# A change to a kernel

A Trainium2 kernel in raw Bass. Each change is traced through the code before it is run; then its result is given, and at the end why.

## The inputs

From the reference program:

~~~python
D_MODEL = 1024
BATCH = 1
SEQ = 512
DEPTH = 1
HEAD_DIM = 64
BLK = 128
A_GROUPS = ((128, 1), (512, 4), (2048, 16))
A_HEADS = 4
B_Q_HEADS = 8
B_KV_HEADS = 2
B_WINDOW = 128
C_HEADS = 4
N_BRANCH = 3
NUM_BUCKETS = 32
MAX_DISTANCE = max(w for w, _ in A_GROUPS)
D_FF = 4 * D_MODEL
CONV_WIDTH = 3
EPS = 1e-6
A_WIDTH = A_HEADS * HEAD_DIM
B_WIDTH = B_Q_HEADS * HEAD_DIM
C_WIDTH = C_HEADS * HEAD_DIM
B_GROUP = B_Q_HEADS // B_KV_HEADS
N_A_GROUP_HEADS = len(A_GROUPS) * A_HEADS
N_BIAS_HEADS = N_A_GROUP_HEADS + B_Q_HEADS
A_QKV_COLS = 3 * N_A_GROUP_HEADS * HEAD_DIM
B_Q_COLS = B_WIDTH
B_KV_COLS = 2 * B_KV_HEADS * HEAD_DIM
C_QKV_COLS = 3 * C_WIDTH
GATE_COLS = N_BRANCH * D_MODEL
OFF_B_Q = A_QKV_COLS
OFF_B_KV = OFF_B_Q + B_Q_COLS
OFF_C = OFF_B_KV + B_KV_COLS
OFF_GATE = OFF_C + C_QKV_COLS
IN_COLS = OFF_GATE + GATE_COLS
SCALE = HEAD_DIM ** -0.5
DEPTH_2 = 2
N_META = 16
CHUNK = 128
D_MIX = D_MODEL
RET_HEADS = 4
RET_DK = 128
RET_DV = 128
RET_THETA = 10000.0
def setup_inputs(seed=0):
    out = dict(first_inputs(seed))
    for name, value in second_inputs(seed + 1).items():
        if name != "x":
            out[name + "_2"] = value
    return out
def setup_inputs(seed=0):
    import zlib
    import numpy as np
    out = dict(_drawn_inputs(seed))
    spreads = {}
    factors = {'sinks': 4.407, 'diff_lambda_k1_2': 6.89, 'diff_lambda_k2_2': 8.0}
    for name, (base, spread) in spreads.items():
        noise = np.random.default_rng([zlib.crc32(name.encode()), seed]).standard_normal(out[name].shape)
        drawn = base * np.exp(spread * noise) if base else spread * noise
        out[name] = __import__('jax').numpy.asarray(drawn.astype(out[name].dtype))
    for name, factor in factors.items():
        out[name] = (out[name] * factor).astype(out[name].dtype)
    return out
~~~

## The kernel

This version passes the check below. Parts that the changes do not touch are left out, as marked.

~~~python
import math
from contextlib import ExitStack
import numpy as np
import concourse.bass as bass
from concourse import mybir
F32 = mybir.dt.float32
F32R = mybir.dt.float32r
ACT = mybir.ActivationFunctionType
ALU = mybir.AluOpType
AX = mybir.AxisListType
P = 128
DM = 1024
KT = DM // P
SEQ = 512
META = 16
T1, T2 = SEQ, SEQ + META
# ... lines 17 to 24 left out
FF1_HALF = FF1_TILES // 2
# ... lines 26 to 29 left out
LAYERS = 2
FF2_TILES = 2816 // P
KH = KT // 2
BLK = KH * P
PLAIN = 3
N_WIN = FF2_TILES - PLAIN
RQ, RK, DQ, DK, RV, DV, RG = 0, 4, 8, 12, 16, 20, 24
N_MIX = 28
RET_HEADS = DIFF_HEADS = 4
U_QKV = 0
U_MERGE = U_QKV + N_QKV
U_OUT1 = U_MERGE + 4 * KT
# ... lines 42 to 48 left out
G_OUT1 = 0
# ... lines 50 to 55 left out
def _columns(sizes):
    at, out = 0, {}
# ... lines 58 to 77 left out
def program(nc, x_d, meta_d, stream_d, params_d, const1_d, const2_d, bias_lhs_d, bias_rhs_d, scratch, out_d):
    ctx = ExitStack()
    with ctx:
        def alloc(stack, name, shape, dt=F32):
            return stack.enter_context(nc.sbuf_tensor(name, shape, dt))
        def sem(name):
            return ctx.enter_context(nc.semaphore(name))
# ... lines 85 to 89 left out
        w_raw = alloc(ctx, "w_raw", [P, 2, KT * P])
        w_hi = alloc(ctx, "w_hi", [P, 2, KT * P], F32R)
        w_lo = alloc(ctx, "w_lo", [P, 2, KT * P], F32R)
        tmp = alloc(ctx, "tmp", [P, 4, T2])
        norm_work = alloc(ctx, "norm_work", [P, 2 * T2])
        sumsq, std = norm_work[:, 0:T2], norm_work[:, T2:2 * T2]
# ... lines 96 to 101 left out
        m_small = alloc(ctx, "m_small", [META, 3, 2 * DIFF_HEADS])
        bn = alloc(ctx, "bn", [P, 2, NBLK + 1, 6])
# ... lines 104 to 109 stand in the diff
        gate_half = alloc(ctx, "gate_half", [P, 3, KT])
        a_neg = alloc(ctx, "a_neg", [P, NBLK, A_HEADS])
# ... lines 112 to 120 left out
        ident, ones, eps = par("ident"), par("ones"), par("eps")
# ... lines 122 to 134 left out
        with ExitStack() as s:
# ... lines 136 to 140 left out
            with ExitStack() as t:
                y_merge = alloc(t, "y_merge", [P, KT, SEQ])
# ... lines 143 to 164 left out
        with ExitStack() as s:
# ... lines 166 to 170 left out
            s1_raw = alloc(s, "s1_raw", [P, 2, BLK])
            s3_raw = alloc(s, "s3_raw", [P, 2, BLK])
# ... lines 173 to 200 left out
        ps = ctx.enter_context(nc.psum_tensor("ps", [P, 8, 512], F32))
        w_arrived = [sem("w_arrived0"), sem("w_arrived1")]
        hi_done, lo_done = sem("hi_done"), sem("lo_done")
        unit_done = sem("unit_done")
        slot_free = [sem("slot_free0"), sem("slot_free1")]
        gain_in, small_in, meta_in, x_again = sem("gain_in"), sem("small_in"), sem("meta_in"), sem("x_again")
# ... lines 207 to 209 left out
        bias_out, bias_ready = sem("bias_out"), sem("bias_ready")
        lam_dot, lam_exp = sem("lam_dot"), sem("lam_exp")
# ... lines 212 to 218 stand in the diff
        oa_read, ob_read, oc_read = sem("oa_read"), sem("ob_read"), sem("oc_read")
        tb1_done, tb1_read = sem("tb1_done"), sem("tb1_read")
# ... lines 221 to 241 left out
        sc_done, sd_done, st_done, state_done = sem("sc_done"), sem("sd_done"), sem("st_done"), sem("state_done")
        ro_done, bn_done, r_rstd_done, rn_done = sem("ro_done"), sem("bn_done"), sem("r_rstd_done"), sem("rn_done")
# ... lines 244 to 251 stand in the diff
        y_out, y_sent = sem("y_out"), [sem(f"y_sent{k}") for k in range(4)]
        def wait(eng, s, value):
            if not (isinstance(value, int) and value <= 0):
                eng.wait_ge(s, value)
        def at(i):
            return slice(i, i + 1) if isinstance(i, int) else bass.ds(i, 1)
        def tile(t, i, n):
            return t[:, at(i), 0:n].rearrange("p a n -> p (a n)")
        def halves(ap, n):
            return ap.rearrange("p (a n) -> p a n", a=1 if n == T1 else 2)
        def bank(b, n):
            return ps[:, b:b + 1, 0:T1] if n == T1 else ps[:, b:b + 2, 0:T2 // 2]
# ... lines 264 to 270 stand in the diff
                  + [("B", u, b) for u in range(2) for b in range(NBLK)])
        N1 = len(units1)
# ... lines 273 to 304 left out
        def blocks1(n):
            kind, _, b = units1[n]
# ... lines 307 to 313 left out
        def neg_max1(n):
            kind, _, b = units1[n]
            return {"A": a_neg[:, b, :], "D": od_r[:, b, :, HD + 1], "B": stat[:, 8 + 4 * (n % 2):12 + 4 * (n % 2)]}[kind]
        def row_sum1(n, k):
            kind, _, b = units1[n]
# ... lines 319 to 339 left out
        HALF = T2 // 2
# ... lines 341 to 360 left out
        def ffn2_base(which, L):
            return (U_B2 // 2 + UNITS_LAYER // 2 * L + which * (UNITS_FF2 + N_MIX + KT) // 2,
                    G_B2 // 2 + GROUPS_LAYER // 2 * L + which * (GROUPS_FF2 + KT) // 2,
                    FF1_TILES + FF2_TILES * (2 * L + which))
        def ffn2_tokens(which, L):
            return T1 if (which, L) == (1, LAYERS - 1) else T2
# ... lines 367 to 370 left out
        LO = {"s1": 1, "w1": 2, "w22": 3, "s2": 4, "s4": 5, "s3": 6}
        PRODUCT = {"s1": 1, "w11": 2, "w12": 3, "w22": 4, "s2": 5, "s4": 6, "s3": 7}
        COPY = {"s1": 1, "w11": 2, "w22": 3, "s2": 4}
        def win_first(which, L):
            return N_WIN * (2 * L + which)
        def landed(which, L, i, q):
            return 16 * ((N_WIN // 2 + (1 - q)) * (2 * L + which) + i + 1)
        def win_pairs(eng, body):
            with eng.Fori(0, N_WIN // 2) as i:
                for q in range(2):
                    body(2 * i + q, i, q)
# ... lines 382 to 385 left out
        def win_copies(n):
            hn = n // 2
            return h_spare[:, 0:KH, hn:2 * hn]
        def ffn2_banks(which, L):
            return (0, 2) if (which, L) == (0, 0) else (2, 0)
# ... lines 391 to 397 left out
        def _(sp):
            def send(i):
                for s in range(2):
                    wait(sp, lo_done, 2 * i + s - 1)
                    sp.dma_start(w_raw[:, s, :], stream_d[at(2 * i + s), :, :].rearrange("a p n -> (a p) n")
                                 ).then_inc(w_arrived[s], 16)
            for p in range(N_JOBS1):
                wait(sp, lo_done, p - 1)
                sp.dma_start(w_raw[:, p % 2, :], stream_d[stream1(p), :, :]).then_inc(w_arrived[p % 2], 16)
# ... lines 407 to 433 stand in the diff
                u0 = mix_base(L)[0]
                with sp.Fori(first, u0) as i:
                    send(i)
                for p in range(N_MIX):
                    sp.wait_ge(lo_done, 2 * u0 + p - 1)
                    sp.dma_start(w_raw[:, p % 2, :], stream_d[2 * u0 + order[p], :, :]).then_inc(w_arrived[p % 2], 16)
                first = ffn2_loads(1, L, u0 + N_MIX // 2)
            with sp.Fori(first, N_STREAM // 2) as i:
                send(i)
            for s in range(2):
                sp.wait_ge(w_arrived[s], 16 * (N_STREAM // 2))
            for k in range(KT):
                sp.wait_ge(y_out, k + 1)
                sp.dma_start(out_d[k, :, :], tmp[:, k % 4, 0:SEQ]).then_inc(y_sent[k % 4], 16)
# ... lines 448 to 450 left out
        def _(pool):
# ... lines 452 to 476 left out
            pool.memset(power[:, :], -0.5)
            def inverse_root(out, mean_square, done):
# ... lines 479 to 485 stand in the diff
                    if k == "m":
                        pool.wait_ge(odm_read, L + 1)
                        inverse_root(m_small[:, 2, 0:4], m_small[:, 2, 4:8], m_rstd_done)
                    else:
                        pool.wait_ge(od_read, ND * L + 4 * k + 4)
                        inverse_root(d_rstd[:, k % 2, :], d_ssq[:, k % 2, :], d_rstd_done)
# ... lines 492 to 497 stand in the diff
                act.wait_ge(w_arrived[s], 16 * half + 16)
# ... lines 499 to 504 stand in the diff
                    act.wait_ge(sq_read, KT * (q + 1))
                nc.scalar.activation(halves(std[:, 0:n], n), bank(4, n), ACT.Sqrt, bias=eps,
                                     scale=1.0 / DM).then_inc(std_done, 1)
            def h_upper(q, k, gain_at, n):
                nc.scalar.activation(h_hi[:, at(k), 0:n].rearrange("p a n -> p (a n)"), tile(xT, k, n), ACT.Identity,
                                     scale=par("gain")[:, at(gain_at * KT + k)]
                                     ).then_inc(h_hi_done, 1)
            def h_upper_burst(q, k, gain_at, n):
                h_upper(q, k, gain_at, n)
                wait(act, sq_read, KT * q + k - 1)
                nc.scalar.activation(tmp[:, 2 + k % 2, 0:n], xT[:, k, 0:n], ACT.Square).then_inc(sq_tile, 1)
# ... lines 516 to 541 left out
            def turned(n):
                s = n % 2
                for j, blocks in enumerate(t_batches(n)):
                    act.wait_ge(t_done, batch_at[n] + j + 1)
                    first, k = blocks[0][1], len(blocks)
# ... lines 547 to 549 left out
            def row_out(n):
                kind, _, b = units1[n]
# ... lines 552 to 566 left out
            def b_back(n):
                _, u, b = units1[n]
                act.wait_ge(tb1_done, n - NAD + 1)
                nc.scalar.activation(xT[:, 2 + 2 * u:4 + 2 * u, P * b:P * (b + 1)][:, :, ::-1],
                                     ps[:, tb1_bank(n), 0:2 * P].rearrange("p (c n) -> p c n", n=P), ACT.Copy).then_inc(tb1_read, 1)
            def v_copy(p):
                t, b0 = slot_vt[p]
                act.wait_ge(vt_done, list(slot_vt).index(p) + 1)
                nc.scalar.activation(qkv[:, t, :], ps[:, b0, :], ACT.Copy).then_inc(vt_read, 1)
            def c_exps(c):
# ... lines 577 to 579 left out
                nc.scalar.activation(soft, logit[:, s, :], ACT.Abs)
                act.drain()
# ... lines 582 to 587 stand in the diff
                nc.scalar.activation(logit[:, s, :], logit[:, s, :], ACT.Exp).then_inc(wts_done, 1)
            def c_out(c):
                lo, s = HD * (c % 2), c % 2
                act.wait_ge(co_done, c + 1)
                nc.scalar.activation(xT[lo:lo + HD, 6 + c // 2, 0:SEQ], ps[lo:lo + HD, 3 * s, :], ACT.Copy).then_inc(oc_read, 1)
            def o_upper(t):
# ... lines 594 to 599 left out
                nc.scalar.activation(o_hi[:, t, :], xT[:, t, 0:SEQ], ACT.Copy).then_inc(oh_done, 1)
            def gate_tanh(p):
                _, m, n = jobs1[p]
# ... lines 603 to 608 left out
            for p in range(2, N_JOBS1):
# ... lines 610 to 635 left out
                    o_upper(t)
                if jobs1[p][0] == "branch":
# ... lines 638 to 648 stand in the diff
                h_upper_burst(1, k, 2, T1)
            stat_root(2, T1, 1)
            for part in range(2):
                u0 = U_FF1 + UNITS_FF1_HALF * part
                with act.Fori(0, FF1_HALF) as j:
                    jj = FF1_HALF * part + j
                    for s in range(2):
                        split_hi(*following(u0 // 2 + j, s))
                        act.wait_ge(slot_free[s], (G_FF1 + GROUPS_FF1_HALF * part) // 2 + j + 1)
                        nc.scalar.activation(cv[:, s, :], u_pad[:, s, 2:], ACT.Identity,
                                             scale=conv[:, at(jj + FF1_TILES * s), 2],
                                             bias=conv[:, at(jj + FF1_TILES * s), 3]).then_inc(tap_done, 1)
                    act.wait_ge(conv_done, 2 * jj + 1)
                    nc.scalar.activation(tmp[:, 0, 0:SEQ], cv[:, 0, :], ACT.Gelu_apprx_tanh).then_inc(gelu_done, 1)
                    act.wait_ge(a_tmp, jj + 1)
                    nc.scalar.activation(tile(f1_hi, j, SEQ), tmp[:, 1, 0:SEQ], ACT.Copy).then_inc(ah_done, 1)
                with act.Fori(0, KT) as m:
                    for s in range(2):
# ... lines 667 to 682 stand in the diff
                n_tok = ffn2_tokens(which, L)
                hn, E0, z = n_tok // 2, win_first(which, L), 2 * L + which
                copies = win_copies(n_tok)
                def silu(j):
                    act.wait_ge(slot_free[0], g0 + j + 1)
                    nc.scalar.activation(tmp[:, 0, 0:n_tok], tmp[:, 0, 0:n_tok], ACT.Silu).then_inc(silu_done, 1)
# ... lines 689 to 696 stand in the diff
                    nc.scalar.activation(w_hi[:, 0, :], w_raw[:, q, :], ACT.Copy).then_inc(win_hi, 1)
                def w22_upper(i, q):
                    act.wait_ge(w22_in[q], landed(which, L, i, q))
                    nc.scalar.activation(w_hi[:, 1, 0:BLK], tmp[:, 2 + q, 0:BLK], ACT.Copy).then_inc(win_hi, 1)
                def s2_upper(E):
                    act.wait_ge(win_sum, E + 1)
                    nc.scalar.activation(w_hi[:, 1, BLK:], s2_raw, ACT.Copy).then_inc(win_hi, 1)
# ... lines 704 to 709 stand in the diff
                def copy_out(bank_no, slot, scale=1.0):
                    nc.scalar.activation(copies[:, slot, :], ps[:, bank_no, 0:hn], ACT.Copy, scale=scale).then_inc(copied, 1)
                def f_upper(k):
                    if k >= PLAIN:
                        act.wait_ge(f_done, E0 + k - PLAIN + 1)
                    nc.scalar.activation(f2_hi[:, k, 0:n_tok], f2[:, k, 0:n_tok], ACT.Copy).then_inc(ah_done, 1)
                def win_pair(e, i, q):
                    E, (by, bx, _, bz) = E0 + e, win_banks(q)
                    ni, nq = next_place(i, q)
# ... lines 719 to 725 stand in the diff
                    w1_upper(ni, nq)
                    after(E, "w22")
                    copy_out(bz, 2)
                    w22_upper(ni, nq)
                    after(E, "s2")
# ... lines 731 to 737 left out
                def down_upper(s):
                    act.wait_ge(w_arrived[s], 16 * (u0 + FF2_TILES) + 16)
                    nc.scalar.activation(w_hi[:, s, :], w_raw[:, s, :], ACT.Copy).then_inc(hi_done, 1)
                def last_pair():
                    e = N_WIN - 1
                    E, (by, bx, _, bz) = E0 + e, win_banks(0)
                    act.sem_inc(hi_done, 2 * N_WIN)
                    after(E, "s1")
                    act.wait_ge(slot_free[1], g0 + PLAIN + e)
# ... lines 747 to 749 left out
                    after(E, "w11")
# ... lines 751 to 760 stand in the diff
                    copy_out(bx, 1)
                    down_upper(1)
                    for k in range(7, 9):
# ... lines 764 to 770 stand in the diff
                t_upper(0, t1_hi)
                t_upper(1, t3_hi)
                silu(1)
# ... lines 774 to 780 stand in the diff
                act.wait_ge(unit_done, 2 * u0 + 6)
                w22_upper(0, 0)
                s2_upper(E0)
                s4_upper()
                s3_upper(0, 0)
                win_pairs(act, win_pair)
                last_pair()
                q = 3 + 3 * L + 2 * which
                def down_tile(i, s, first=False):
# ... lines 790 to 798 left out
                    if (which, L) != (1, LAYERS - 1):
                        act.wait_ge(slot_free[s], g0 + FF2_TILES + i + 1)
                        h_upper(q, 2 * i + s, q + 2, T2)
                down_tile(0, 0, first=True)
                down_tile(0, 1)
                with act.Fori(1, KT // 2) as i:
# ... lines 805 to 811 stand in the diff
                n_out = mixed_tokens(L)
                def swap(p, part):
# ... lines 814 to 816 left out
                    cols, step = slice(HALF * part, end), 32 if t >= DQ else 64
                    if p and not part:
                        act.wait_ge(half_a, (N_MIX - 1) * L + p)
                    else:
                        act.wait_ge(unit_done, 2 * u0 + p + 1)
# ... lines 822 to 946 left out
                def out_pair(i):
                    for s in range(2):
                        split_hi(*following(u0 + i, s))
                        act.wait_ge(slot_free[s], g0 + i - N_MIX // 2 + 1)
# ... lines 951 to 957 stand in the diff
                mixer(L)
                ffn2(1, L)
        @block.vector
        def _(dve):
            V = nc.vector
            def split_lo(half, s):
                dve.wait_ge(hi_done, 2 * half + s + 1)
                V.tensor_tensor(w_lo[:, s, :], w_raw[:, s, :], w_hi[:, s, :].bitcast(F32), ALU.subtract
                                ).then_inc(lo_done, 1)
# ... lines 967 to 970 left out
            def h_lower(q, k, gain_at, n):
                dve.wait_ge(h_hi_done, KT * q + k + 1)
                V.scalar_tensor_tensor(h_lo[:, at(k), 0:n].rearrange("p a n -> p (a n)"), tile(xT, k, n),
                                       par("gain")[:, at(gain_at * KT + k)],
                                       h_hi[:, at(k), 0:n].rearrange("p a n -> p (a n)").bitcast(F32),
                                       ALU.mult, ALU.subtract).then_inc(h_lo_done, 1)
            def add_square(src, n, inc=None):
                V.tensor_tensor(tmp[:, 3, 0:n], src, src, ALU.mult)
                dve.drain()
                last = V.tensor_tensor(sumsq[:, 0:n], sumsq[:, 0:n], tmp[:, 3, 0:n], ALU.add)
                if inc is not None:
                    last.then_inc(inc, 1)
            def new_x(q, k, x, n, last=False):
                dve.drain()
                V.tensor_tensor(tmp[:, 3, 0:n], x, x, ALU.mult)
# ... lines 986 to 992 stand in the diff
                        V.scalar_tensor_tensor(tmp[:, k % 2, 0:SEQ], y[:, k, :], gain[:, at(y_gain), k],
# ... lines 994 to 1061 left out
            def c_logits(c):
# ... lines 1063 to 1066 left out
                for kb in range(NBLK):
                    bk, col, nq, place = c_place(kb)
# ... lines 1069 to 1115 left out
            def c_rest(c):
                s = c % 2
                dve.wait_ge(cum_done, c + 1)
                for kb in range(NBLK):
                    bk, col, nq, place = c_place(kb)
# ... lines 1121 to 1168 left out
                if jobs1[p][0] == "branch":
                    merged_lower(jobs1[p][1])
# ... lines 1171 to 1183 stand in the diff
            stat_inverse(2, T1)
            for part in range(2):
                u0 = U_FF1 + UNITS_FF1_HALF * part
                g0 = G_FF1 + GROUPS_FF1_HALF * part
                with dve.Fori(0, FF1_HALF) as j:
                    jj = FF1_HALF * part + j
                    for s in range(2):
                        dve.wait_ge(unit_done, u0 + 2 * j + s + 1)
                        V.tensor_tensor(u_pad[:, s, 2:], ps[:, 2 * s, :], rstd[:, 0:SEQ], ALU.mult
                                        ).then_inc(slot_free[s], 1)
# ... lines 1194 to 1198 left out
                        V.scalar_tensor_tensor(cv[:, s, :], u_pad[:, s, 0:SEQ], conv[:, at(jj + FF1_TILES * s), 0],
                                               cv[:, s, :], ALU.mult, ALU.add).then_inc(conv_done, 1)
                    dve.drain()
                    dve.wait_ge(gelu_done, jj + 1)
                    V.tensor_tensor(tmp[:, 1, 0:SEQ], tmp[:, 0, 0:SEQ], cv[:, 1, :], ALU.mult).then_inc(a_tmp, 1)
                    dve.wait_ge(ah_done, jj + 1)
                    V.tensor_tensor(tile(f1_lo, j, SEQ), tmp[:, 1, 0:SEQ], tile(f1_hi, j, SEQ).bitcast(F32),
                                    ALU.subtract).then_inc(al_done, 1)
                if part == 1:
                    V.memset(sumsq[:, :], 0.0)
                with dve.Fori(0, KT // 2) as i:
# ... lines 1210 to 1216 stand in the diff
                            V.tensor_copy(y, ps[:, 2 * s, :]).then_inc(slot_free[s], 1)
# ... lines 1218 to 1240 stand in the diff
            dve.wait_ge(meta_in, 16)
            add_normed(y_ffn, 3, 2, 4, T2)
# ... lines 1243 to 1245 left out
            def ffn2(which, L):
                u0, g0, a0 = ffn2_base(which, L)
                at_bank = ffn2_banks(which, L)
                n_tok, last = ffn2_tokens(which, L), (which, L) == (1, LAYERS - 1)
                hn, E0, z = n_tok // 2, win_first(which, L), 2 * L + which
# ... lines 1251 to 1253 left out
                def plain_gate(j):
                    dve.drain()
                    dve.wait_ge(unit_done, 2 * (u0 + j) + 1)
                    V.tensor_tensor(halves(gate_, n_tok), bank(at_bank[0], n_tok), r, ALU.mult).then_inc(slot_free[0], 1)
                def plain_up(j):
                    dve.wait_ge(unit_done, 2 * (u0 + j) + 2)
                    dve.wait_ge(silu_done, a0 - FF1_TILES + j + 1)
                    V.tensor_tensor(halves(f2[:, j, 0:n_tok], n_tok), bank(at_bank[1], n_tok), halves(gate_, n_tok), ALU.mult
                                    ).then_inc(slot_free[1], 1)
                def t_lower(n, hi, lo):
# ... lines 1264 to 1276 stand in the diff
                def lower(E, name, lo, raw, hi):
                    dve.wait_ge(win_hi, 6 * E + LO[name])
                    V.tensor_tensor(lo, raw, hi.bitcast(F32), ALU.subtract).then_inc(win_lo, 1)
                def s1_lower(E, q):
                    lower(E, "s1", wx_lo[:, 0, :], s1_raw[:, q, :], wx_hi[:, 0, :])
# ... lines 1282 to 1328 left out
                def last_pair():
# ... lines 1330 to 1332 left out
                    dve.sem_inc(lo_done, 2 * N_WIN)
# ... lines 1334 to 1341 left out
                    split_lo(u0 + FF2_TILES, 1)
                    gate_right(E, 0)
                    for k in range(7, 9):
                        f_lower(k)
# ... lines 1346 to 1352 stand in the diff
                plain_gate(1)
                split_lo(*following(u0 + 1, 0))
# ... lines 1355 to 1357 left out
                split_lo(*following(u0 + 1, 1))
# ... lines 1359 to 1368 left out
                s3_lower(E0, 0)
                win_pairs(dve, win_pair)
                last_pair()
                V.memset(sumsq[:, :], 0.0)
                q = 3 + 3 * L + 2 * which
                def down_tile(i, s, first=False):
# ... lines 1375 to 1383 stand in the diff
                    dve.wait_ge(unit_done, 2 * (u0 + FF2_TILES) + 6 * i + 3 * s + 3)
                    x = tile(xT, 2 * i + s, n_tok)
                    y = tmp[:, 2, 0:n_tok]
                    V.tensor_tensor(halves(y, n_tok), bank(at_bank[s], n_tok), r, ALU.mult)
# ... lines 1388 to 1400 stand in the diff
            def mixer(L):
                dve.drain()
                dve.sem_inc(sumsq_done, 1)
                stat_inverse(q + 2, n_tok)
            def mixer(L):
                u0, g0 = mix_base(L)
# ... lines 1407 to 1432 left out
                def gate(p):
# ... lines 1434 to 1634 left out
                r_lower(3)
                V.memset(sumsq[:, :], 0.0)
# ... lines 1637 to 1651 stand in the diff
                ffn2(0, L)
                mixer(L)
                ffn2(1, L)
            for k in range(KT):
                wait(dve, y_sent[k % 4], 16 * (k // 4))
                V.scalar_tensor_tensor(tmp[:, k % 4, 0:SEQ], xT[:, k, 0:SEQ], gain[:, N_GAINS - 1, k:k + 1],
                                       rstd[:, 0:SEQ], ALU.mult, ALU.mult).then_inc(y_out, 1)
        @block.tensor
        def _(pe):
            T = nc.tensor
            def unit(half, s, out, x_hi, x_lo, ks, n, start=True, stop=True, step=None):
                pe.wait_ge(lo_done, 2 * half + s + 1)
                for j, k in enumerate(ks):
                    if step is not None:
                        step(k)
                    for r, (w, x) in enumerate(((w_hi, x_hi), (w_hi, x_lo), (w_lo, x_hi))):
                        for p, c0, c1 in parts(n):
                            last = T.matmul(out[:, p, :], w[:, s, j * P:(j + 1) * P], x[:, k, c0:c1],
                                            start=start and j == 0 and r == 0,
                                            stop=stop and j == len(ks) - 1 and r == 2)
                last.then_inc(unit_done, 1)
            def sum_features(r, n):
                pe.wait_ge(sumsq_done, streamed_sums(r))
                for p, c0, c1 in parts(n):
                    last = T.matmul(bank(4, n)[:, p, :], ones, sumsq[:, c0:c1], start=True, stop=True)
                last.then_inc(stat_ps, 1)
            def carry():
                pe.sem_inc(carried, 1)
# ... lines 1680 to 1686 stand in the diff
                def step(k):
                    if k:
                        square(k - 1)
                    pe.wait_ge(h_lo_done, KT * q + k + 1)
                return step, lambda: square(KT - 1)
            def streamed(q, r, n):
# ... lines 1693 to 1698 stand in the diff
            unit(0, 0, bank(6, T1), h_hi, h_lo, range(KT), T1, step=step)
            rest()
            unit(0, 1, bank(7, T1), h_hi, h_lo, range(KT), T1)
# ... lines 1702 to 1762 left out
            def c_products(p, c):
# ... lines 1764 to 1766 left out
                for kb in range(NBLK):
                    bk, col, nq, _ = c_place(kb)
# ... lines 1769 to 1809 left out
            def c_sums(c):
# ... lines 1811 to 1813 left out
                for kb in range(NBLK):
                    bk, col, nq, place = c_place(kb)
                    last = T.matmul(ps[:, 3 * s + bk, col:col + nq], tri, soft[:, place:place + nq],
                                    start=True, stop=kb == NBLK - 1)
                    for later in range(kb + 1, NBLK):
                        _, _, nl, pl = c_place(later)
# ... lines 1820 to 1822 left out
            def c_values(c):
# ... lines 1824 to 1826 left out
                for kb in range(NBLK):
                    _, _, nq, place = c_place(kb)
# ... lines 1829 to 1869 left out
            for part in range(2):
# ... lines 1871 to 1876 left out
                if part == 0:
                    step, rest = burst(1, 2, T1)
# ... lines 1879 to 1893 left out
            def first_pair(u0, g0, n, at_bank, step, rest=None):
                pe.wait_ge(slot_free[0], g0)
                unit(u0, 0, bank(at_bank[0], n), h_hi, h_lo, range(KT), n, step=step)
                if rest is not None:
                    rest()
                pe.wait_ge(slot_free[1], g0)
                unit(u0, 1, bank(at_bank[1], n), h_hi, h_lo, range(KT), n)
            def ffn2(which, L):
                u0, g0, a0 = ffn2_base(which, L)
                at_bank = ffn2_banks(which, L)
                n_tok = ffn2_tokens(which, L)
                def up_pair(j):
                    for s in range(2):
# ... lines 1907 to 1913 stand in the diff
                left, right = slice(0, hn), slice(hn, 2 * hn)
                def product(E, lo_at, out, w_up, w_low, x_up, x_low, k0, cols, start=True, stop=True, shared=False):
                    pe.wait_ge(win_lo, 6 * E + lo_at)
                    for j in range(KH):
# ... lines 1918 to 1940 left out
                def down_tile(i, s, first=False):
# ... lines 1942 to 1945 left out
                    for n in range(3):
                        c, ks = 3 * s + n, range(KT * n, min(KT * (n + 1), FF2_TILES))
# ... lines 1948 to 1956 left out
            def mixer(L):
                u0, g0 = mix_base(L)
# ... lines 1959 to 2199 left out
                with pe.Fori(i0 + 1, (N_MIX + KT) // 2) as i:
                    for s in range(2):
                        pe.wait_ge(slot_free[s], g0 + i - i0)
                        out_part(i, s, [4, 5, 6, 7, 0, 1, 2, 3], first=True, last_part=True)
            step, rest = burst(2, 4, T2)
# ... lines 2205 to 2211 stand in the diff
            sum_features(4 + 3 * LAYERS, T1)
def bucket(dist):
# ... lines 2214 to 2259 left out
def kernel(**inp):
# ... lines 2261 to 2277 left out
    gate = tiles(w_in, off_gate + np.arange(3 * DM)).transpose(1, 0, 2, 3).reshape(3, KT, KT, P, P)
# ... lines 2279 to 2283 left out
    up = tiles(a["w_up"][0], np.arange(2 * FF1_TILES * P)).transpose(1, 0, 2, 3)
    up = up.reshape(2, FF1_TILES, KT, P, P).transpose(1, 0, 2, 3, 4)
    down = tiles(a["w_down"][0], np.arange(DM))
# ... lines 2287 to 2357 left out
~~~

## The check

Each version is built for the chip and then run in the instruction-level simulator with its race detector on. The run must end, and the outputs must be finite and agree with the reference within bounds. A version can fail by a data race, a semaphore race, a deadlock, NaN or inf, wrong values, a read of memory that it has not written, or a refusal by the build. The simulator fills memory that was never written with NaN and refuses most reads of bytes that still belong to an earlier tile.

## Change 1, to the kernel above

~~~diff
--- before.py
+++ after.py
@@ -104,6 +104,7 @@
         mv = alloc(ctx, "mv", [P, 2, NBLK + 1, 2])
         r_rstd = alloc(ctx, "r_rstd", [P, 2, NBLK + 1])
         power = alloc(ctx, "power", [P, NBLK + 1])
+        warm = alloc(ctx, "warm", [P, 2])
         neg_lam = alloc(ctx, "neg_lam", [P, LAYERS])
         subw = alloc(ctx, "subw", [P, LAYERS])
         gn_half = alloc(ctx, "gn_half", [P, LAYERS * 4])
@@ -212,7 +213,6 @@
         sumsq_done, stat_ps, std_done = sem("sumsq_done"), sem("stat_ps"), sem("std_done")
         x_new, h_hi_done, h_lo_done = sem("x_new"), sem("h_hi_done"), sem("h_lo_done")
         sq_tile, sq_read = sem("sq_tile"), sem("sq_read")
-        ysq_read = sem("ysq_read")
         px1_free, vt_done, vt_read = sem("px1_free"), sem("vt_done"), sem("vt_read")
         s_done, l_done, p_done = sem("s_done"), sem("l_done"), sem("p_done")
         t_done, t_read, o_done = sem("t_done"), sem("t_read"), sem("o_done")
@@ -244,8 +244,8 @@
         rb_done, ry_done, rh_done, rl_done = sem("rb_done"), sem("ry_done"), sem("rh_done"), sem("rl_done")
         carried = sem("carried")
         wg_in, w22_in = [sem("wg_in0"), sem("wg_in1")], [sem("w22_in0"), sem("w22_in1")]
-        s1_base = [sem("s1_base0"), sem("s1_base1")]
-        s1_sum = sem("s1_sum")
+        s1_base, s1_in = [sem("s1_base0"), sem("s1_base1")], [sem("s1_in0"), sem("s1_in1")]
+        s3_base, s3_in = [sem("s3_base0"), sem("s3_base1")], [sem("s3_in0"), sem("s3_in1")]
         win_sum, win_hi, win_lo = sem("win_sum"), sem("win_hi"), sem("win_lo")
         product_done, copied, f_done = sem("product_done"), sem("copied"), sem("f_done")
         hf_done, t_sum, t_hi_done, t_lo_done = sem("hf_done"), sem("t_sum"), sem("t_hi_done"), sem("t_lo_done")
@@ -264,7 +264,7 @@
         def parts(n):
             return [(0, 0, T1)] if n == T1 else [(0, 0, T2 // 2), (1, T2 // 2, T2)]
         def streamed_sums(r):
-            return 1 if isinstance(r, int) and r == 1 else 2 if isinstance(r, int) and r == 3 else r - 2
+            return KT * (1 if isinstance(r, int) and r == 1 else 2 if isinstance(r, int) and r == 3 else r - 2)
         def following(half, s):
             return half + 1, s
         units1 = ([("A", 0, b) for b in range(NBLK)] + [("D", 0, r) for r in range(4)]
@@ -407,27 +407,34 @@
             def win_load(which, L, e, i, q, first=False):
                 unit, E = 2 * (ffn2_base(which, L)[0] + PLAIN + e), win_first(which, L) + e
                 gate, up = (stream_d[at(unit + n), :, :].rearrange("a p n -> (a p) n") for n in range(2))
-                if first:
-                    sp.wait_ge(lo_done, unit - 1 - q)
-                else:
+                if not first:
                     sp.wait_ge(win_lo, 6 * (E - 2) + LO["w22"])
-                sp.dma_start(w_raw[:, q, :], gate).then_inc(wg_in[q], 16)
+                    sp.dma_start(w_raw[:, q, :], gate).then_inc(wg_in[q], 16)
+                sp.dma_start(s1_raw[:, q, :], up[:, BLK:]).then_inc(s1_base[q], 16)
                 sp.dma_start(tmp[:, 2 + q, 0:BLK], up[:, BLK:]).then_inc(w22_in[q], 16)
-                sp.dma_start(s1_raw[:, q, :], up[:, 0:BLK]).then_inc(s1_base[q], 16)
+                if not first:
+                    sp.wait_ge(win_lo, 6 * (E - 2) + LO["s3"])
+                sp.dma_start(s3_raw[:, q, :], gate[:, 0:BLK]).then_inc(s3_base[q], 16)
             def ffn2_loads(which, L, first):
                 u0 = ffn2_base(which, L)[0]
                 with sp.Fori(first, u0 + PLAIN) as i:
                     send(i)
                 for q in range(2):
                     win_load(which, L, q, 0, q, first=True)
+                for q in range(2):
+                    gate = 2 * (u0 + PLAIN + q)
+                    sp.wait_ge(lo_done, 2 * (u0 + PLAIN) - 1 + q)
+                    sp.dma_start(w_raw[:, q, :], stream_d[gate, :, :]).then_inc(wg_in[q], 16)
                 with sp.Fori(1, N_WIN // 2) as i:
                     for q in range(2):
                         win_load(which, L, 2 * i + q, i, q)
                 win_load(which, L, N_WIN - 1, N_WIN // 2, 0)
-                sp.wait_ge(lo_done, 2 * (u0 + FF2_TILES) - 1)
+                down = 2 * (u0 + FF2_TILES)
                 for s in range(2):
+                    sp.wait_ge(win_lo, 6 * (win_first(which, L) + N_WIN - 1 - s) + LO["w1"])
                     sp.sem_inc(w_arrived[s], 16 * N_WIN)
-                return u0 + FF2_TILES
+                    sp.dma_start(w_raw[:, s, :], stream_d[down + s, :, :]).then_inc(w_arrived[s], 16)
+                return u0 + FF2_TILES + 1
             first = N_JOBS1 // 2
             for L in range(LAYERS):
                 first = ffn2_loads(0, L, first)
@@ -479,7 +486,23 @@
                 nc.gpsimd.tensor_scalar(out, mean_square, EPS, None, ALU.add)
                 pool.drain()
                 nc.gpsimd.tensor_tensor(out, out, power[0:out.shape[0], 0:out.shape[1]], ALU.pow).then_inc(done, 1)
+            def win_add(which, L, e, i, q):
+                unit = 2 * (ffn2_base(which, L)[0] + PLAIN + e)
+                w21 = stream_d[at(unit + 1), :, 0:BLK].rearrange("a p n -> (a p) n")
+                pool.wait_ge(s1_base[q], landed(which, L, i, q))
+                pool.sem_inc(carried, 1)
+                pool.dma_start(s1_raw[:, q, :], w21, accum_op=ALU.add).then_inc(s1_in[q], 16)
+                pool.wait_ge(s3_base[q], landed(which, L, i, q))
+                pool.sem_inc(carried, 1)
+                pool.dma_start(s3_raw[:, q, :], w21, accum_op=ALU.add).then_inc(s3_in[q], 16)
+            def ffn2_sums(which, L):
+                win_pairs(pool, lambda e, i, q: win_add(which, L, e, i, q))
+                win_add(which, L, N_WIN - 1, N_WIN // 2, 0)
             for L in range(LAYERS):
+                ffn2_sums(0, L)
+                pool.wait_ge(small_in, 16)
+                pool.drain()
+                inverse_root(warm[:, 0:1], eps, carried)
                 for k in (0, 1, "m", 2, 3):
                     if k == "m" and L == LAYERS - 1:
                         continue
@@ -492,6 +515,7 @@
                 for h in range(RET_HEADS):
                     pool.wait_ge(bn_done, 4 * L + h + 1)
                     inverse_root(r_rstd[:, h % 2, :], mv[:, h % 2, :, 1], r_rstd_done)
+                ffn2_sums(1, L)
         @block.scalar
         def _(act):
             def split_hi(half, s):
@@ -499,6 +523,7 @@
                 wait(act, unit_done, 2 * half + s - 1)
                 nc.scalar.activation(w_hi[:, s, :], w_raw[:, s, :], ACT.Copy).then_inc(hi_done, 1)
             def stat_root(r, n, q=None):
+                nc.scalar.activation(warm[:, 1:2], eps, ACT.Sqrt)
                 if q is None:
                     act.wait_ge(stat_ps, streamed_sums(r))
                 else:
@@ -582,6 +607,7 @@
                 nc.scalar.activation(soft, soft, ACT.Exp, scale=-1.0)
                 act.drain()
                 nc.scalar.activation(soft, soft, ACT.Ln, bias=1.0).then_inc(cp_done, 1)
+                nc.scalar.activation(warm[:, 1:2], eps, ACT.Exp)
             def c_weights(c):
                 s = c % 2
                 act.wait_ge(cum_read, c + 1)
@@ -638,11 +664,11 @@
                     merged_upper(jobs1[p][1])
             with act.Fori(0, KT // 2) as i:
                 for s in range(2):
+                    act.wait_ge(unit_done, U_OUT1 + 2 * i + s + 1)
+                    act.wait_ge(sumsq_done, 2 * i + s)
+                    nc.scalar.activation(tmp[:, 2 + s, 0:SEQ], ps[:, 2 * s, :], ACT.Square).then_inc(sq_tile, 1)
+                    nc.scalar.activation(tile(y_merge, 2 * i + s, SEQ), ps[:, 2 * s, :], ACT.Copy).then_inc(slot_free[s], 1)
                     split_hi(*following(U_OUT1 // 2 + i, s))
-                    act.wait_ge(unit_done, U_OUT1 + 2 * i + s + 1)
-                    nc.scalar.activation(tile(y_merge, 2 * i + s, SEQ), ps[:, 2 * s, :], ACT.Copy)
-                    act.wait_ge(ysq_read, 2 * i + s)
-                    nc.scalar.activation(tmp[:, 2 + s, 0:SEQ], ps[:, 2 * s, :], ACT.Square).then_inc(slot_free[s], 1)
             stat_root(1, T1)
             for k in range(KT):
                 act.wait_ge(x_new, k + 1)
@@ -667,16 +693,16 @@
                         split_hi(*following(u0 // 2 + FF1_HALF + m, s))
             stat_root(3, T1)
             act.wait_ge(meta_in, 16)
-            def plain_h(which, L):
+            def plain_h(which, L, ks):
                 n_tok = ffn2_tokens(which, L)
                 act.wait_ge(unit_done, 2 * ffn2_base(which, L)[0])
-                for k in range(KT):
+                for k in ks:
                     nc.scalar.activation(f2[:, PLAIN + k, 0:n_tok], xT[:, k, 0:n_tok], ACT.Identity,
                                          scale=gain[:, 4 + 3 * L + 2 * which, k:k + 1]).then_inc(hf_done, 1)
             for k in range(KT):
                 act.wait_ge(x_new, KT + k + 1)
                 h_upper_burst(2, k, 4, T2)
-            plain_h(0, 0)
+            plain_h(0, 0, range(KH))
             stat_root(4, T2, 2)
             def ffn2(which, L):
                 u0, g0, a0 = ffn2_base(which, L)
@@ -689,8 +715,8 @@
                 def t_upper(n, dst):
                     act.wait_ge(t_sum, 4 * z + n + 1)
                     nc.scalar.activation(dst[:, :, 0:hn], f2_sums(n, hn), ACT.Copy).then_inc(t_hi_done, 1)
-                def s1_upper(E, q):
-                    act.wait_ge(s1_sum, E + 1)
+                def s1_upper(i, q):
+                    act.wait_ge(s1_in[q], landed(which, L, i, q))
                     nc.scalar.activation(wx_hi[:, 0, :], s1_raw[:, q, :], ACT.Copy).then_inc(win_hi, 1)
                 def w1_upper(i, q):
                     act.wait_ge(wg_in[q], landed(which, L, i, q))
@@ -704,6 +730,7 @@
                 def s4_upper():
                     nc.scalar.activation(wx_hi[:, 1, :], s4_raw, ACT.Copy).then_inc(win_hi, 1)
                 def s3_upper(i, q):
+                    act.wait_ge(s3_in[q], landed(which, L, i, q))
                     nc.scalar.activation(wx_hi[:, 2, :], s3_raw[:, q, :], ACT.Copy).then_inc(win_hi, 1)
                 def after(E, product):
                     act.wait_ge(product_done, 7 * E + PRODUCT[product])
@@ -719,7 +746,7 @@
                     after(E, "s1")
                     act.wait_ge(slot_free[1], g0 + PLAIN + e)
                     copy_out(by, 3, -1.0)
-                    s1_upper(E + 1, nq)
+                    s1_upper(ni, nq)
                     after(E, "w11")
                     copy_out(bx, 0)
                     after(E, "w12")
@@ -751,10 +778,9 @@
                     copy_out(bx, 0)
                     for k in range(3, 5):
                         f_upper(k)
-                    after(E, "w12")
-                    down_upper(0)
                     after(E, "w22")
                     copy_out(bz, 2)
+                    down_upper(0)
                     for k in range(5, 7):
                         f_upper(k)
                     after(E, "s2")
@@ -764,7 +790,9 @@
                         f_upper(k)
                     silu(PLAIN + e)
                     after(E, "s3")
-                split_hi(*following(u0, 0))
+                plain_h(which, L, range(KH, KT))
+                if (which, L) == (0, 0):
+                    split_hi(*following(u0, 0))
                 silu(0)
                 split_hi(*following(u0, 1))
                 split_hi(*following(u0 + 1, 0))
@@ -774,7 +802,7 @@
                 t_upper(2, t2_hi)
                 t_upper(3, t4_hi)
                 split_hi(*following(u0 + 1, 1))
-                s1_upper(E0, 0)
+                s1_upper(0, 0)
                 act.wait_ge(unit_done, 2 * u0 + 5)
                 w1_upper(0, 0)
                 silu(2)
@@ -805,7 +833,8 @@
                     for s in range(2):
                         down_tile(i, s)
                 if which == 1 and L < LAYERS - 1:
-                    plain_h(0, L + 1)
+                    plain_h(0, L + 1, range(KH))
+                    split_hi(*following(ffn2_base(0, L + 1)[0], 0))
                 stat_root(q + 2, n_tok)
             def mixer(L):
                 u0, g0 = mix_base(L)
@@ -951,7 +980,8 @@
                         h_upper(q, 2 * i + s - N_MIX, q + 2, n_out)
                 with act.Fori(N_MIX // 2, (N_MIX + KT) // 2) as i:
                     out_pair(i)
-                plain_h(1, L)
+                plain_h(1, L, range(KH))
+                split_hi(*following(ffn2_base(1, L)[0], 0))
                 stat_root(q + 2, n_out)
             for L in range(LAYERS):
                 ffn2(0, L)
@@ -986,7 +1016,7 @@
                 if not last:
                     h_lower(q, k, q + 2, n)
                 dve.drain()
-                V.tensor_tensor(sumsq[:, 0:n], sumsq[:, 0:n], tmp[:, 3, 0:n], ALU.add)
+                V.tensor_tensor(sumsq[:, 0:n], sumsq[:, 0:n], tmp[:, 3, 0:n], ALU.add).then_inc(sumsq_done, 1)
             def add_normed(y, y_gain, q, gain_at, n):
                 for k in range(KT + 1):
                     if k < KT:
@@ -1171,13 +1201,12 @@
             V.memset(sumsq[:, :], 0.0)
             with dve.Fori(0, KT // 2) as i:
                 for s in range(2):
+                    dve.drain()
+                    dve.wait_ge(sq_tile, KT + 2 * i + s + 1)
+                    V.tensor_tensor(sumsq[:, 0:SEQ], sumsq[:, 0:SEQ], tmp[:, 2 + s, 0:SEQ], ALU.add).then_inc(sumsq_done, 1)
                     split_lo(*following(U_OUT1 // 2 + i, s))
-                    dve.drain()
-                    dve.wait_ge(slot_free[s], G_OUT1 // 2 + i + 1)
-                    V.tensor_tensor(sumsq[:, 0:SEQ], sumsq[:, 0:SEQ], tmp[:, 2 + s, 0:SEQ], ALU.add).then_inc(ysq_read, 1)
-            dve.drain()
-            dve.sem_inc(sumsq_done, 1)
             stat_inverse(1, T1)
+            dve.wait_ge(slot_free[1], G_OUT1 // 2 + KT // 2)
             dve.wait_ge(x_again, 16)
             add_normed(y_merge, 1, 1, 2, T1)
             V.memset(u_pad[:, :, 0:2], 0.0)
@@ -1210,7 +1239,6 @@
                     for s in range(2):
                         m = 2 * i + s
                         split_lo(*following(u0 // 2 + FF1_HALF + m, 0))
-                        split_lo(*following(u0 // 2 + FF1_HALF + m, 1))
                         dve.wait_ge(unit_done, u0 + 2 * FF1_HALF + 2 * m + 2)
                         y = tile(y_ffn, m, SEQ)
                         if part == 0:
@@ -1218,23 +1246,25 @@
                         else:
                             V.tensor_tensor(y, y, ps[:, 2 * s, :], ALU.add).then_inc(slot_free[s], 1)
                             dve.drain()
-                            add_square(y, SEQ)
+                            add_square(y, SEQ, sumsq_done)
                             dve.drain()
+                        split_lo(*following(u0 // 2 + FF1_HALF + m, 1))
                 dve.drain()
-            dve.sem_inc(sumsq_done, 1)
             stat_inverse(3, T1)
             def h_parts(n_tok):
                 hn = n_tok // 2
                 hf = f2[:, PLAIN:PLAIN + KT, :]
                 return hn, hf[:, 0:KH, 0:hn], hf[:, 0:KH, hn:2 * hn], hf[:, KH:KT, 0:hn], hf[:, KH:KT, hn:2 * hn]
             def t_early(which, L):
-                hn, b11, b12, _, b22 = h_parts(ffn2_tokens(which, L))
+                hn, b11, b12, _, _ = h_parts(ffn2_tokens(which, L))
                 dve.wait_ge(hf_done, KT * (2 * L + which) + KH)
                 V.tensor_tensor(f2_sums(0, hn), b11, b12, ALU.subtract).then_inc(t_sum, 1)
+                if (which, L) != (0, 0):
+                    split_lo(*following(ffn2_base(which, L)[0], 0))
+            def t_late(which, L):
+                hn, _, b12, b21, b22 = h_parts(ffn2_tokens(which, L))
                 dve.wait_ge(hf_done, KT * (2 * L + which) + KT)
                 V.tensor_tensor(f2_sums(1, hn), b22, b12, ALU.subtract).then_inc(t_sum, 1)
-            def t_late(which, L):
-                hn, _, _, b21, b22 = h_parts(ffn2_tokens(which, L))
                 V.scalar_tensor_tensor(f2_sums(2, hn), f2_sums(0, hn), -1.0, b22, ALU.mult, ALU.subtract).then_inc(t_sum, 1)
                 dve.drain()
                 V.tensor_tensor(f2_sums(3, hn), b21, f2_sums(2, hn), ALU.add).then_inc(t_sum, 1)
@@ -1264,13 +1294,8 @@
                     dve.wait_ge(t_hi_done, 4 * z + n + 1)
                     V.tensor_tensor(lo[:, :, 0:hn], f2_sums(n, hn), hi[:, :, 0:hn].bitcast(F32), ALU.subtract).then_inc(t_lo_done, 1)
                 def sums(i, q):
-                    dve.wait_ge(s1_base[q], landed(which, L, i, q))
+                    dve.wait_ge(s1_in[q], landed(which, L, i, q))
                     dve.wait_ge(wg_in[q], landed(which, L, i, q))
-                    dve.wait_ge(w22_in[q], landed(which, L, i, q))
-                    V.tensor_tensor(s3_raw[:, q, :], s1_raw[:, q, :], w_raw[:, q, 0:BLK], ALU.add)
-                    dve.drain()
-                    V.tensor_tensor(s1_raw[:, q, :], s1_raw[:, q, :], tmp[:, 2 + q, 0:BLK], ALU.add).then_inc(s1_sum, 1)
-                    dve.drain()
                     V.tensor_tensor(s2_raw, s1_raw[:, q, :], w_raw[:, q, 0:BLK], ALU.add)
                     dve.drain()
                     V.tensor_tensor(s4_raw, s2_raw, w_raw[:, q, BLK:], ALU.add).then_inc(win_sum, 1)
@@ -1346,7 +1371,8 @@
                     up_both(E, 0)
                     gated(e)
                 plain_gate(0)
-                split_lo(*following(u0, 0))
+                if (which, L) == (0, 0):
+                    split_lo(*following(u0, 0))
                 plain_up(0)
                 t_late(which, L)
                 split_lo(*following(u0, 1))
@@ -1375,9 +1401,11 @@
                     if first:
                         for k in range(9, 16):
                             f_lower(k)
-                    for n in range(3):
+                    def next_low(n):
                         c = 3 * s + n
                         split_lo(*following(u0 + FF2_TILES + 3 * i + c // 2, c % 2))
+                    for n in range(2):
+                        next_low(n)
                         if first and n == 0:
                             for k in range(16, FF2_TILES):
                                 f_lower(k)
@@ -1388,13 +1416,12 @@
                     dve.drain()
                     V.scalar_tensor_tensor(x, y, 0.5, x, ALU.mult, ALU.add).then_inc(slot_free[s], 1)
                     new_x(q, 2 * i + s, x, n_tok, last)
+                    next_low(2)
                 down_tile(0, 0, first=True)
                 down_tile(0, 1)
                 with dve.Fori(1, KT // 2) as i:
                     for s in range(2):
                         down_tile(i, s)
-                dve.drain()
-                dve.sem_inc(sumsq_done, 1)
                 if which == 1 and L < LAYERS - 1:
                     t_early(0, L + 1)
                 stat_inverse(q + 2, n_tok)
@@ -1637,15 +1664,13 @@
                 q = 4 + 3 * L
                 def out_pair(i):
                     for s in range(2):
-                        split_lo(*following(u0 + i, s))
                         dve.wait_ge(unit_done, 2 * (u0 + i) + s + 1)
                         x = tile(xT, 2 * i + s - N_MIX, n_out)
                         V.tensor_tensor(halves(x, n_out), halves(x, n_out), bank((6, 0)[s], n_out), ALU.add).then_inc(slot_free[s], 1)
                         new_x(q, 2 * i + s - N_MIX, x, n_out)
+                        split_lo(*following(u0 + i, s))
                 with dve.Fori(N_MIX // 2, (N_MIX + KT) // 2) as i:
                     out_pair(i)
-                dve.drain()
-                dve.sem_inc(sumsq_done, 1)
                 t_early(1, L)
                 stat_inverse(q + 2, n_out)
             for L in range(LAYERS):
@@ -1680,7 +1705,7 @@
             def burst(q, r, n):
                 def square(k):
                     pe.wait_ge(small_in, 16)
-                    pe.wait_ge(sq_tile, KT * q + k + 1)
+                    pe.wait_ge(sq_tile, KT * (q + (q > 0)) + k + 1)
                     for p, c0, c1 in parts(n):
                         last = T.matmul(bank(4, n)[:, p, :], ones, tmp[:, 2 + k % 2, c0:c1], start=k == 0, stop=k == KT - 1)
                     last.then_inc(sq_read, 1)
@@ -1693,6 +1718,10 @@
                 def step(k):
                     if k == KT - 1:
                         sum_features(r, n)
+                    pe.wait_ge(h_lo_done, KT * q + k + 1)
+                return step
+            def h_tile(q):
+                def step(k):
                     pe.wait_ge(h_lo_done, KT * q + k + 1)
                 return step
             step, rest = burst(0, 0, T1)
@@ -1907,7 +1936,7 @@
                         pe.wait_ge(slot_free[s], g0 + j)
                         unit(u0 + j, s, bank(at_bank[s], n_tok), h_hi, h_lo, range(KT), n_tok)
                 if which == 1:
-                    first_pair(u0, g0, n_tok, at_bank, streamed(4 + 3 * L, 6 + 3 * L, n_tok))
+                    first_pair(u0, g0, n_tok, at_bank, h_tile(4 + 3 * L), lambda: sum_features(6 + 3 * L, n_tok))
                 for j in range(1, PLAIN):
                     up_pair(j)
                 hn, E0, z = n_tok // 2, win_first(which, L), 2 * L + which
@@ -2205,7 +2234,7 @@
             first_pair(*ffn2_base(0, 0)[:2], T2, ffn2_banks(0, 0), step, rest)
             for L in range(LAYERS):
                 if L:
-                    first_pair(*ffn2_base(0, L)[:2], T2, ffn2_banks(0, L), streamed(2 + 3 * L, 4 + 3 * L, T2))
+                    first_pair(*ffn2_base(0, L)[:2], T2, ffn2_banks(0, L), h_tile(2 + 3 * L), lambda: sum_features(4 + 3 * L, T2))
                 ffn2(0, L)
                 mixer(L)
                 ffn2(1, L)
~~~

### Trace

1. The diff, in order.
 - `warm` [P,2] is added (SBUF, 8 bytes a partition). `ysq_read` and `s1_sum` are dropped; `s1_in`, `s3_base`, `s3_in` are added.
 - `streamed_sums` is multiplied by KT = 8.
 - SP: `win_load` loads up[BLK:] into `s1_raw` and gate[0:BLK] into `s3_raw`; the first gate loads come later; the first down tiles are loaded explicitly.
 - Pool: `win_add` issues accumulating DMAs; a warm `pow` is added.
 - ACT: warm activations, reordered y_merge work, `plain_h` in halves, `s1_upper`/`s3_upper` waits, `down_upper(0)` moved, early `split_hi`.
 - DVE: `sumsq_done` per tile in `new_x`, in the y_merge loop and in `add_square`; the separate `sem_inc(sumsq_done, 1)` lines are removed; `sums` is shortened; `split_lo` calls are moved.
 - PE: burst `sq_tile` offset, `h_tile`, and `sum_features` as `rest`.

2. `warm`. ACT reads `eps` in `stat_root` before any statistics wait. Has `eps` arrived? For the first root, `h_upper_burst(0, 7, ...)` has waited `sq_read` ≥ 6, and PE's `square` waits `small_in` ≥ 16 first. That orders the read. Pool waits `small_in` itself. The two engines write different columns, and the printed code never reads `warm`. Both operands of the Pool `pow` are SBUF.

3. Values in `win_add`. Base w22 plus w21 gives s1, as before; base w11 plus w21 gives s3, as before. The accumulate is issued from Pool, which the Trainium skill's DMA page requires. That page also warns that an accumulate beside another access of the same bytes loses data, so the base must have landed: `pool.wait_ge(s1_base[q], landed(...))`. N_WIN = 22 - 3 = 19, so q=0 has 10 windows and q=1 has 9. For z=0, i=0 the wait is 16; for z=1, q=0, i=0 it is 16*(10+1) = 176, one past the 10 loads of z=0. The full count is awaited.

4. Reuse of those buffers. For window E, SP waits `win_lo` ≥ 6(E-2)+3 before reloading `s1_raw`. Its lower part is number 1, and `sums` preceded that in the passing order because `s1_upper` needed `s1_sum`. `s3_raw` waits for 6(E-2)+6, its own lower part. The first loads have no wait of their own, but the preceding `send` waited `lo_done` ≥ 2(u0+3)-2 = 2u0+4. DVE has then passed `plain_gate(0)` and `t_late`, hence the statistic and the uses of tmp 2 and 3. The overlays of `s1_raw` in omitted lines cannot be checked.

5. Down loads. For s=0 SP waits 6(E0+18)+2 and for s=1 6(E0+17)+2, each the last w1 lower part in that `w_raw` slot. `w_arrived` becomes 16(u0+3)+16*19+16 = 16(u0+22)+16, exactly what `down_upper` awaits. SP resumes at u0+23, which matches.

6. y_merge loop. At i=0, s=0 ACT waits `unit_done`, then `sumsq_done` ≥ 0, writes tmp[2] and increments `sq_tile` to KT+1 = 9. DVE waits KT+0+0+1 = 9 and increments `sumsq_done` to 1. At i=1, s=0 ACT waits `sumsq_done` ≥ 2, so tmp[2] from tile 0 is free. At i=3, s=1 DVE waits 16 and `sumsq_done` reaches 8. The later bursts offset `sq_tile` by one extra KT through `q + (q > 0)`: q=1, k=0 waits 17. That agrees.

7. Sum of squares, PE side. `sum_features(1, T1)` waits `sumsq_done` ≥ `streamed_sums(1)` = 8, which step 6 supplies. For r=3 it waits 16, and `add_square(y, SEQ, sumsq_done)` in part 1 adds 8 more. For r=5 it waits 8*3 = 24 after eight `new_x` calls; r=10 gives 64. PE's use of the multiplied function is right.

8. Who else calls `streamed_sums`? ACT does, in `stat_root`: `if q is None: act.wait_ge(stat_ps, streamed_sums(r))`. This waits on `stat_ps`, not `sumsq_done`. Only the `warm` line before it was added; the wait is unchanged in the diff.
 The producer is `sum_features`: its matmuls run over `parts(n)`, and after the loop comes `last.then_inc(stat_ps, 1)`. That is one increment per statistic, not KT, and the hunks do not alter it.
 At `stat_root(1, T1)` ACT now waits for `stat_ps` ≥ 8. Before the change it waited for 1, met by the first sum. After `sum_features(1, T1)` `stat_ps` is 1.

9. Can `stat_ps` reach 8 some other way? Bursts increment `sq_read`, and their roots pass q and take the other branch. The streamed sums are r = 1, 3, 5, 6, 7, 8, 9, 10: eight in the whole program, the eighth being the last `sum_features(4 + 3 * LAYERS, T1)`. The second sum needs FF1, whose inputs come from `h_upper_burst(1, k, ...)` on ACT, behind this very wait. DVE's `stat_inverse(1, T1)` depends on the root, and `add_normed(y_merge, ...)` follows it. PE then needs `h_lo_done` for the burst of FF1. The chain is ACT waits for PE's later sums, PE waits for h, and h waits for ACT. Omitted PE lines are untouched by the diff, and no printed line increments `stat_ps` by KT.

10. The remaining places. `t_early` waits KH and `t_late` waits KT of `hf_done`; ACT issues the second `plain_h` half before `silu(0)`, so `plain_up(0)` and `t_late` can proceed. The early `split_hi(*following(u0, 0))` waits `unit_done` ≥ 2u0+1; PE finishes that unit before `sum_features`, and its `h_tile` steps wait only for `h_lo_done`. `next_low(2)` after `new_x` is harmless: the tile's third unit needs only the n=0 split. `down_upper(0)` after w22 is later than its old point, and the w12 reads of `w_hi[:, 0]` are over.

11. Weighing. Steps 2 to 7 and 10 show no printed fault; aliasing in omitted lines remains a small doubt. Step 8 is certain on every schedule: the factor KT suits `sumsq_done` but also raises ACT's threshold on `stat_ps`, which still counts one per statistic. ACT should stop at `stat_root(1, T1)` with `stat_ps` at 1 of 8, with DVE, PE, SP and Pool stalled behind it. The forecast is a deadlock.

Verdict before the run: it deadlocks (chance of passing: 4 in 100).

### Result

The version deadlocked.

~~~text
DeadlockException: Deadlock detected!
simulate(): machine quiescent with 24 timeline(s) still parked — deadlock:
  core 0 I-11007: parked on SemWait { wait: SyncWait { sync_type: semaphore, id: 133, ant_name: Some("h_lo_done"), wait_mode: sem_ge_imm, wait_value: Some(9), wait_reg: None }, receive_overhead_ns: 29 }
  core 0 I-1779: parked on SemWait { wait: SyncWait { sync_type: semaphore, id: 129, ant_name: Some("stat_ps"), wait_mode: sem_ge_imm, wait_value: Some(8), wait_reg: None }, receive_overhead_ns: 8 }
[cut]
~~~

## Trying a fix

Step 8 found this. I-1779 is ACT at `stat_root(1, T1)`, parked on `stat_ps` ≥ 8 with one produced; I-11007 is PE's `burst(1, 2, T1)`, parked on `h_lo_done` ≥ 9. KT belongs only on PE's `sumsq_done` wait. The message is cut after these two waits.

~~~diff
--- before.py
+++ after.py
@@ -265,5 +265,5 @@
             return [(0, 0, T1)] if n == T1 else [(0, 0, T2 // 2), (1, T2 // 2, T2)]
         def streamed_sums(r):
-            return KT * (1 if isinstance(r, int) and r == 1 else 2 if isinstance(r, int) and r == 3 else r - 2)
+            return 1 if isinstance(r, int) and r == 1 else 2 if isinstance(r, int) and r == 3 else r - 2
         def following(half, s):
             return half + 1, s
@@ -1697,5 +1697,5 @@
                 last.then_inc(unit_done, 1)
             def sum_features(r, n):
-                pe.wait_ge(sumsq_done, streamed_sums(r))
+                pe.wait_ge(sumsq_done, KT * streamed_sums(r))
                 for p, c0, c1 in parts(n):
                     last = T.matmul(bank(4, n)[:, p, :], ones, sumsq[:, c0:c1], start=True, stop=True)
~~~

ACT again awaits sum numbers 1 to 8 on `stat_ps`, while PE awaits 8 to 64 on `sumsq_done`, matching eight increments for each streamed sum. No producer or buffer changes. The deadlock hid everything after the first streamed sum: the accumulating DMAs, the earlier base loads, the split `plain_h` and any left-out use of `carried` are untested. The printed counts for them agree, so a pass is likely, with some doubt for overlays. Chance of passing: 86 in 100.

The patched version passed the check.

The pass confirms that the deadlock came from the threshold and that the counts of all eight streamed sums work in the simulator; the patched version was not run on a chip. The patch cures the fault: the threshold of 1 for the first root returns and PE still awaits every tile. It adds no order and gives up no part of the change. The printed lines show no other caller of `streamed_sums` to mend. The pass does not prove the other hunks one by one.

## Why change 1 failed

The rule comes from the code: a wait must not exceed what can be incremented before it. Before the change both semaphores rose once per streamed sum, so one unscaled `streamed_sums` served both. The Trainium skill's hang page lists unsatisfiable semaphore waits as a cause of kernel hangs, so a chip would hang as well (not run).

The trace in hindsight. Step 8 decided it, and step 9 closed the escape by showing that the second streamed sum already lies behind ACT. Both hold. Step 9 took the effect of `stat_inverse` from left-out lines. Step 2 is wrong that the printed code never reads `warm`: `inverse_root(warm[:, 0:1], eps, carried)` writes that column and then reads it back as `out` in its `ALU.pow` line, after `pool.drain()`. No other printed line reads it, and the forecast did not rest on this. Step 4 left the overlays of `s1_raw` open; the patched version keeps them and passed, which settles that doubt for the simulator only.

To carry over. When a semaphore's increments become finer and a shared helper computes its threshold, list every wait that calls the helper and recount the increments of each semaphore waited on.
